# A change to a kernel

A Trainium2 kernel in raw Bass. Each change is traced through the code before it is run; then its result is given, and at the end why.

## The inputs

From the reference program:

~~~python
D_MODEL = 1024
BATCH = 1
SEQ = 1024
DEPTH = 1
DEC_BATCH = 8
DEC_SEQ = 16
PAST_LEN = 512
CHUNK = 64
N_META = 16
EPS = 1e-6
POOL_GROUPS = 4
POOL_WINDOWS = (2, 4, 8, 16)
POOL_GROUP_DIM = D_MODEL // POOL_GROUPS
POOL_WIDTH = POOL_GROUPS * POOL_GROUP_DIM
POOL_STATE = max(POOL_WINDOWS) - 1
N_HEADS = 8
N_KV_HEADS = 2
HEAD_DIM = D_MODEL // N_HEADS
KV_REP = N_HEADS // N_KV_HEADS
Q_WIDTH = N_HEADS * HEAD_DIM
KV_WIDTH = N_KV_HEADS * HEAD_DIM
N_IDX_HEADS = 4
IDX_DIM = 64
IDX_TOPK = 256
IDX_W_SCALE = (N_IDX_HEADS * IDX_DIM) ** -0.5
ATTN_SCALE = HEAD_DIM ** -0.5
QUERY_BLOCK = 128
ROPE_THETA = 500000.0
ROT_FRACTION = 4
IN_WIDTHS = (POOL_WIDTH, Q_WIDTH, KV_WIDTH, KV_WIDTH, N_IDX_HEADS * IDX_DIM, IDX_DIM, N_IDX_HEADS, D_MODEL, D_MODEL)
SPLIT_POINTS = tuple(int(s) for s in np.cumsum(IN_WIDTHS)[:-1])
IN_WIDTH = sum(IN_WIDTHS)
N_EXPERT_GROUPS = 4
EXPERTS_PER_GROUP = 8
N_EXPERTS = N_EXPERT_GROUPS * EXPERTS_PER_GROUP
EXPERT_TOPK = 2
def setup_inputs(seed: int = 0) -> dict:
    key = jax.random.key(seed)
    ks = jax.random.split(key, 22)
    def nrm(k, shape, scale=1.0):
        return jax.random.normal(k, shape, jnp.float32) * scale
    return {
        'x_prompt': nrm(ks[0], (BATCH, SEQ, D_MODEL)),
        'x_sample': nrm(ks[1], (DEC_BATCH, DEC_SEQ, D_MODEL)),
        'cache_k': nrm(ks[2], (DEPTH, DEC_BATCH, N_META + PAST_LEN, N_KV_HEADS, HEAD_DIM)),
        'cache_v': nrm(ks[3], (DEPTH, DEC_BATCH, N_META + PAST_LEN, N_KV_HEADS, HEAD_DIM)),
        'cache_idx_k': nrm(ks[4], (DEPTH, DEC_BATCH, N_META + PAST_LEN, IDX_DIM)),
        'state_pool': nrm(ks[5], (DEPTH, DEC_BATCH, POOL_STATE, POOL_WIDTH)),
        'meta_tokens': nrm(ks[6], (N_META, D_MODEL)),
        'norm_mix_g': 1.0 + nrm(ks[7], (DEPTH, D_MODEL), 0.01),
        'norm_ffn_g': 1.0 + nrm(ks[8], (DEPTH, D_MODEL), 0.01),
        'norm_final_g': 1.0 + nrm(ks[9], (D_MODEL,), 0.01),
        'w_in': nrm(ks[10], (DEPTH, D_MODEL, IN_WIDTH), D_MODEL ** -0.5),
        'w_pool': nrm(ks[11], (DEPTH, POOL_GROUPS, POOL_GROUP_DIM, POOL_GROUP_DIM), POOL_GROUP_DIM ** -0.5),
        'pool_scale': 1.0 + nrm(ks[12], (DEPTH, POOL_WIDTH), 0.01),
        'w_attn_out': nrm(ks[13], (DEPTH, Q_WIDTH, D_MODEL), Q_WIDTH ** -0.5),
        'w_out': nrm(ks[14], (DEPTH, D_MODEL, D_MODEL), D_MODEL ** -0.5),
        'w_router_group': nrm(ks[15], (DEPTH, D_MODEL, N_EXPERT_GROUPS), D_MODEL ** -0.5),
        'b_router_group': nrm(ks[16], (DEPTH, N_EXPERT_GROUPS), 0.01),
        'w_router_expert': nrm(ks[17], (DEPTH, D_MODEL, N_EXPERTS), D_MODEL ** -0.5),
        'b_router_expert': nrm(ks[18], (DEPTH, N_EXPERTS), 0.01),
        'w_expert_gate': nrm(ks[19], (DEPTH, N_EXPERTS, D_MODEL, D_EXPERT), D_MODEL ** -0.5),
        'w_expert_up': nrm(ks[20], (DEPTH, N_EXPERTS, D_MODEL, D_EXPERT), D_MODEL ** -0.5),
        'w_expert_down': nrm(ks[21], (DEPTH, N_EXPERTS, D_EXPERT, D_MODEL), D_EXPERT ** -0.5),
    }
def setup_inputs(seed=0):
    import zlib
    import numpy as np
    out = dict(_drawn_inputs(seed))
    spreads = {}
    factors = {}
    for name, (base, spread) in spreads.items():
        noise = np.random.default_rng([zlib.crc32(name.encode()), seed]).standard_normal(out[name].shape)
        drawn = base * np.exp(spread * noise) if base else spread * noise
        out[name] = jnp.asarray(drawn.astype(out[name].dtype))
    for name, factor in factors.items():
        out[name] = (out[name] * factor).astype(out[name].dtype)
    return out
~~~

## The kernel

This version passes the check below. Parts that the changes do not touch are left out, as marked.

~~~python
import math
from contextlib import ExitStack
import numpy as np
import concourse.bass as bass
from concourse import mybir
F32 = mybir.dt.float32
F32R = mybir.dt.float32r
BF16 = mybir.dt.bfloat16
I32 = mybir.dt.int32
U32 = mybir.dt.uint32
ALU = mybir.AluOpType
ACT = mybir.ActivationFunctionType
AX = mybir.AxisListType
P = 128
D = 1024
KD = D // P
META = 16
# ... lines 18 to 22 left out
NT = NPT + 1
COLS = META + SEQ + DEC_B * DEC_S
TOK = COLS - META
# ... lines 26 to 29 left out
TOPK_P = 256
TOPK_S = (PAST + DEC_S) // 4
CACHE = META + PAST
SK = CACHE + DEC_S
ATTN_SCALE = HD ** -0.5
IDX_SCALE = (IH * ID) ** -0.5
POOL_STATE = 15
C_Z, C_Q, C_KV, C_IDX, C_GA, C_GB = 0, 1024, 2048, 2560, 2884, 3908
IDXW = IH * ID + ID + IH
NE, DE = 32, 128
# ... lines 40 to 45 stand in the diff
FILL = 11
WARM = 5
BETWEEN = -3.2e38
NEG_BIAS = -1.0e30
K_ID, K_ROPE, K_I32, K_I4, K_SI, K_THR = 0, 128, 128 + 480, 640, 644, 645
K_END = K_THR + OVER_J
K_ALL = K_END + P + 4 * NT
def splits(n, most=512):
    k = -(-n // most)
    w = -(-n // (2 * k)) * 2
    return [(c, min(c + w, n)) for c in range(0, n, w)]
def build(nc, a):
    ctx = ExitStack()
    with ctx:
        def sb(name, shape, dt=F32):
            return ctx.enter_context(nc.sbuf_tensor(name, shape, dt))
        def sem(name):
            return ctx.enter_context(nc.semaphore(name))
        def sems(name, n):
            return [sem(f"{name}{i}") for i in range(n)]
        with ExitStack() as heads_hi:
            o_hi = heads_hi.enter_context(nc.sbuf_tensor("o_hi", [P, HEADS, TOK], F32R))
# ... lines 68 to 81 left out
        RQ = sb("region_q", [P, 9216])
# ... lines 83 to 100 left out
        with ExitStack() as heads_lo_s:
            heads_lo_s.enter_context(nc.sbuf_tensor("sample_stats", [P, 16], F32))
            o_lo_s = heads_lo_s.enter_context(nc.sbuf_tensor("o_lo_sample", [P, HEADS, TOK - SEQ], F32R))
# ... lines 104 to 108 left out
        entry = sb("list_entry", [P, NT * 4], I32)
        nbuf_t = sb("nbuf", [P, 1536])
        small = sb("small", [P, 510])
        small_i = sb("small_i", [P, NT * 2 + 3 * NE + 2 + 3], I32)
# ... lines 113 to 133 left out
        RH = sb("region_h", [P, 9344])
# ... lines 135 to 142 left out
        RT = sb("region_t", [P, 11392])
# ... lines 144 to 161 left out
        RW = sb("region_w", [P, 8192])
        def view(r, off, *dims):
            n = int(np.prod(dims))
            v = r[:, off:off + n]
            if len(dims) == 2:
                v = v.rearrange("p (a b) -> p a b", a=dims[0])
            if len(dims) == 3:
                v = v.rearrange("p (a b c) -> p a b c", a=dims[0], b=dims[1])
            return v
# ... lines 171 to 203 left out
        pjunk = sm(3)
        assert sm_at[0] <= 510
        def ints(off, *dims):
            n = int(np.prod(dims))
            v = small_i[:, off:off + n]
            return v if len(dims) == 1 else v.rearrange("p (a b) -> p a b", a=dims[0])
        posi = ints(0, NT, 2)
        heads = ints(2 * NT, NE, 2)
        gidx = ints(2 * NT + 2 * NE, NE)
# ... lines 213 to 218 stand in the diff
        entry_w = entry[:, :].bitcast(F32).rearrange("p (t q w) -> p t q w", t=NT, q=2)
        over_row = nbuf_t[:, 1504:1536].bitcast(I32)
        NX = 5
        xin = [RK[:, 5184 + D * i:5184 + D * (i + 1)] for i in range(4)] + [RQ[:, 4112:5136]]
        gmix = RQ[:, 3088:4112]
        sqj = RQ[:, 5136:5648].bitcast(BF16)
        empty_i = RS[:, 0:2 * NE * TOK // P].bitcast(I32)
        rope_t = RS[:, 768:1024].rearrange("p (q c) -> p q c", q=4)
        rope_i = RQ[:, 8848:9104].rearrange("p (q c) -> p q c", q=4)
# ... lines 228 to 239 left out
        rel = nbuf_t[:, :].rearrange("p (a b) -> p a b", a=NREL)
# ... lines 241 to 248 left out
        qT = view(RQ, 0, HEADS, TOK)
        zT = view(RQ, 0, 2, COLS)
        wa = view(RQ, 2336, SAMPLE0)
        dT = view(RQ, 3376, 2, TOK)
        sg = view(RQ, 5680, 2, TOK)
        za, zb = view(RS, 0, DEC_B, 31), view(RS, 248, DEC_B, 31)
        nbuf = nbuf_t[:, :].rearrange("p (a b) -> p a b", a=6)
        nflat = nbuf_t[:, :]
        wpool = nflat[:, 0:1024].rearrange("p (g k d) -> p g k d", g=2, k=2)
        zs = nflat[:, 1024:1520].rearrange("p (a b c) -> p a b c", a=2, b=DEC_B)
# ... lines 259 to 261 left out
        PBS = [nbuf_t[:, 0:SK], nbuf_t[:, SK:2 * SK]]
        PTC = view(nbuf_t, 2 * SK, REP, CHUNK)
        kTb = view(RH, 0, 3, KVH * SK)
        vb = view(RH, 3 * KVH * SK, 3, 5 * 256)
        zero = RH[:, 7104:7104 + 272]
# ... lines 267 to 270 left out
        sB = view(RT, 8192, 2, TOK)
# ... lines 272 to 292 left out
        y2 = [view(RW, 2048 * i, 2, D) for i in range(4)] + [view(RT, 8704, 2, D)] + [view(RQ, 2048 * i, 2, D) for i in range(4)]
# ... lines 294 to 322 left out
        r_oh = nflat[:, 0:NT * 2 * NE].rearrange("p (t e) -> p t e", t=NT)
        place_iota = nflat[:, 576:576 + P]
        pairs = view(nflat, 576 + P, NT, 4).rearrange("p t (q w) -> p t q w", q=2)
        r_at_place = view(nflat, 740, 2, P)
        r_entry = view(nflat, 996, 2, 2, 2 * NE)
        h2_last = RT[:, 2048:3072]
        r_if = rtile(NT, 2)
        r_rank = rtile(NT, 2)
# ... lines 331 to 333 left out
        f_flag = view(nflat, 0, OVER_J, NE)
        f_cum = view(nflat, NE * OVER_J, NE * OVER_J)
        f_one = view(nflat, 2 * NE * OVER_J, NE * OVER_J)
        f_junk = view(nflat, 3 * NE * OVER_J, NE * OVER_J)
        f_id = view(nflat, 4 * NE * OVER_J, 1)
        bank = [ctx.enter_context(nc.psum_tensor(f"bank{i}", [P, 512], F32)) for i in range(8)]
        uA_d = nc.dram_tensor("gated_pool_scratch", (KD, P, TOK), F32, kind="Internal").ap()
        sB_d = nc.dram_tensor("gate_b_scratch", (KD, P, TOK), F32, kind="Internal").ap()
        h2_d = nc.dram_tensor("ffn_input_scratch", (TOK, D), F32, kind="Internal").ap()
        y_d = nc.dram_tensor("expert_rows_scratch", (2 * TOK, D), F32, kind="Internal").ap()
        list_d = nc.dram_tensor("expert_lists_scratch", (NE * TOK, 2), I32, kind="Internal").ap()
        lists = list_d.rearrange("(s e) w -> s e w", e=NE)
        over_d = nc.dram_tensor("overflow_table_scratch", (32, 1), I32, kind="Internal").ap()
# ... lines 347 to 464 left out
        x_in = sems("token_rows_in", NX)
# ... lines 466 to 472 left out
        stage_in = sems("w_stage_in", 4)
        idx_in = sems("index_weights_or_rows_in", 4)
        def staged(s):
            if 4 <= s < KD:
                return idx_in[s - 4], 16
            return stage_in[s % 4], 16 * (s // 4 + (1 if s < 4 else 0))
        w_hi_done = sem("w_high_done")
        w_lo_done = sem("w_rest_done")
        h_high = sem("h_high")
        ms1_ready = sem("first_mean_square_ready")
        rstd1_ready = sem("first_rstd_ready")
        hn_ready = sem("h_rows_ready")
        hT_done = sem("h_transposed")
# ... lines 486 to 492 stand in the diff
        tr_evac = sem("transposed_evacuated")
        ix_low = sem("index_rests_ready")
        rope_done = sem("rope_done")
        nat_out = sems("nat_out", 6)
        v_out = sem("v_out")
        kic_in = sem("kic_in")
        sc_done = sem("score_done")
        sc_relu = sem("score_relu")
        sc_acc = sem("score_accumulated")
# ... lines 502 to 508 stand in the diff
        u_out = sems("gated_pool_out", 2)
        sb_out = sems("gate_b_out", 2)
        kb_in = sems("cache_in", 3)
        kb_new = sem("cache_new_keys")
        zero_ready = sem("zero_ready")
        qk_high = sem("queries_and_keys_high")
        qk_low = sem("queries_and_keys_rest")
        k_low1 = sem("second_keys_rest")
        a_s = sem("logits_done")
        a_sm = sem("logits_taken")
        a_max = sem("max_ready")
        a_exp = sem("exp_done")
        a_p = sem("probs_ready")
        a_t = sem("probs_transposed")
        a_te = sem("probs_transposed_evacuated")
        a_o = sem("head_output_done")
# ... lines 525 to 531 stand in the diff
        g2_in = sem("gffn_and_place_numbers_in")
        m_high = sem("merged_high")
        m_low = sem("merged_rest")
        o7_done = sem("out_proj_done")
        x2_ready = sem("x2_ready")
        ms_ready = sem("mean_square_ready")
        h2_ready = sem("h2_ready")
        h2_out = sems("h2_out", 2)
        h2_last_out = sem("last_h2_out")
        t7_done = sem("x2_transposed")
# ... lines 542 to 548 left out
        rank_done = sem("rank_done")
        pos_ready = sem("positions_ready")
        gidx_ready = sem("row_indices_ready")
# ... lines 552 to 559 left out
        ew_in = sems("expert_weights_in", NSLOT)
        hg_in = sems("rows_gathered", 3)
# ... lines 562 to 570 left out
        dn_done = sem("down_done")
        y_ready = sem("y_ready")
        y_out = sems("y_out", 3)
        ov_w = sem("over_weights_in")
        ov_c = sem("over_filler_done")
        ov_g = sem("over_indices_ready")
        over_end = sem("over_rows_all_out")
        ov_l = sem("over_list_in")
        ov_h = sem("over_rows_in")
        ov_y = sem("over_y_out")
# ... lines 581 to 586 stand in the diff
        fin_ready = sem("final_ready")
        fin_out = sem("final_out")
        block = ctx.enter_context(nc.Block())
        w_v = a["w_in"].rearrange("(k p) n -> p k n", p=P)
        @block.sync
        def _(sp):
            def load_x(tt):
                c0, rows = tcols(tt)
                if tt >= NX:
                    sp.wait_ge(hT_done, 2 * (tt - NX + 1))
# ... lines 597 to 643 left out
                if b >= 3:
                    sp.wait_ge(a_o, O_AT["s", b - 3, 0] + 1)
                s = b % 3
                v = vb[:, s, :].rearrange("p (j d) -> p j d", j=5)
                kt = kTb[:, s, :].rearrange("p (g n) -> p g n", g=KVH)
                sp.dma_start(kt[:, :, 0:CACHE], a["ckT"][b].rearrange("g d s -> d g s")).then_inc(kb_in[s], 16)
                sp.dma_start(v[:, 0:4, :], a["cv"][b, 0:512, :].rearrange("(j p) d -> p j d", p=P)).then_inc(kb_in[s], 16)
                sp.dma_start(v[0:16, 4, :], a["cv"][b, 512:CACHE, :]).then_inc(kb_in[s], 16)
                sp.dma_start(v[16:32, 4, :], vS[16 * b:16 * b + 16, 9, :]).then_inc(kb_in[s], 16)
# ... lines 653 to 658 stand in the diff
                sp.dma_start(wao_raw[c % 3], a["w_ao"][c].rearrange("p (k n) -> p k n", k=KD)).then_inc(wao_in[c % 3], 16)
            def load_x2(t):
                sp.dma_start(x2[:, t, :], a["xa"][META + P * t:META + P * (t + 1), :]).then_inc(tile_in[t], 16)
            def load_gates(c):
                sp.dma_start(mT[:, :, c, :], uA_d[c, :, :].rearrange("p (t x) -> p t x", x=P)).then_inc(mu_in[c % 2], 16)
                sp.dma_start(sB[:, c % 2, :], sB_d[c, :, :]).then_inc(sbi_in[c % 2], 16)
            sp.wait_ge(a_sm, S_AT[PG[6]])
            load_wao(0)
            for b in range(3, DEC_B):
                cache_in(b)
            sp.wait_ge(a_oe, NG_ALL)
            sp.dma_start(nflat[:, 576:740], a["consts"][:, K_END:K_ALL]).then_inc(g2_in, 16)
            for s in range(2):
                sp.wait_ge(u_out[s], 64)
# ... lines 673 to 678 stand in the diff
            sp.dma_start(wout, w_o).then_inc(wo_in, 16)
            load_x2(0)
            for c in range(2, KD):
                if c + 1 < KD:
                    load_wao(c + 1)
                sp.wait_ge(b6_evac, 3 * (c - 1))
                load_gates(c)
            sp.wait_ge(b6_done, 18)
            for t in range(1, 4):
# ... lines 688 to 716 left out
            sp.dma_start(over_d[31:32, :], over_i[0:1, 1:2]).then_inc(over_out, 16)
            sp.wait_ge(over_out, 32)
            sp.dma_start(over_row[0:1, 0:MAX_OVER], over_d.rearrange("n o -> o n")[:, 0:MAX_OVER]).then_inc(over_in, 16)
            sp.dma_start(over_row[0:1, 31:32], over_d.rearrange("n o -> o n")[:, 31:32]).then_inc(over_in, 16)
            for e in range(NE - NSLOT):
                sp.wait_ge(dn_done, e + 1)
                load_e(e + NSLOT)
            sp.wait_ge(dn_done, NE)
            sp.dma_start(gfin, a["gfin"]).then_inc(gfin_in, 16)
# ... lines 726 to 732 stand in the diff
                dst = a["o_y"][t * P:(t + 1) * P, :] if t < NPT else a["o_ys"]
                sp.dma_start(dst, x2[:, t, :]).then_inc(fin_out, 16)
            sp.wait_ge(fin_out, 16 * NT)
            for s in range(6):
                sp.wait_ge(nat_out[s], out_count(s, N_K))
            sp.wait_ge(v_out, 160)
            for s in range(2):
                sp.wait_ge(pool_out[s], 128)
        @block.tensor
        def _(pe):
# ... lines 743 to 860 left out
            def pool_prod(g):
                pe.wait_ge(win_done, 2 * g + 2)
                pe.wait_ge(wp_in[g % 2], 16 * (g // 2 + 1))
# ... lines 864 to 972 left out
            for st in STEPS[1:]:
# ... lines 974 to 984 left out
                pe.wait_ge(zero_ready, 3)
# ... lines 986 to 1114 left out
            def down(slot, par):
# ... lines 1116 to 1118 left out
                last.then_inc(dn_done, 1)
# ... lines 1120 to 1161 left out
                        for j in range(4):
                            k = 4 * hf + j
                            last = nc.tensor.transpose(bank[4 + hf][:, j * P:(j + 1) * P], hg[:, 0, k * P:(k + 1) * P], ident)
                    last.then_inc(te_done, 1)
                    pe.wait_ge(te_evac, 2 * NE + 1 + it)
                    pe.wait_ge(ov_w, 48 * it + 48)
                    gate_up(0, 0, 0)
                    pe.wait_ge(act_ready, NE + 1 + it)
                    down(0, 0)
# ... lines 1171 to 1177 stand in the diff
                    mm(b, ident, y2[t][:, 1, cs], start=False, stop=False)
                    mm(b, ident, x2[:, t, cs], start=False, stop=True).then_inc(y1_pe, 1)
        @block.scalar
        def _(act):
            cp = nc.scalar.copy
            act.dma_start(ident, a["consts"][:, K_ID:K_ID + P]).then_inc(ident_in, 16)
            act.dma_start(gmix, a["gmix"]).then_inc(g1_in, 16)
            act.dma_start(consts[:, P:K_END], a["consts"][:, P:K_END]).then_inc(const_in, 16)
            def square1(tt):
# ... lines 1187 to 1235 left out
            def evac_tr(key):
# ... lines 1237 to 1257 left out
                elif kind == "qi":
                    act.wait_ge(zero_ready, 1)
# ... lines 1260 to 1450 left out
                act.wait_ge(eexp_in, t + 1)
                nc.scalar.activation(r_ex, r_dv, ACT.Exp).then_inc(eexp_done, 1)
            def merged_upper(t):
                if t >= 2:
                    act.wait_ge(o7_done, 2 * t - 2)
                cp(m_hi[t % 2][:, :, :], mT[:, t, :, :]).then_inc(m_high, 1)
            def wout_upper(hf):
                for k in range(KD):
                    cp(w_out_hi[:, k, hf * 512:(hf + 1) * 512], wout[:, k, hf * 512:(hf + 1) * 512]).then_inc(wao_high, 1)
# ... lines 1460 to 1466 stand in the diff
            wout_upper(1)
            act.wait_ge(b6_evac, 24)
            x2t(0, 0)
            for t in range(1, NT + 1):
                if t + 1 < NT:
                    merged_upper(t + 1)
                if t < NT:
                    norm2(t - 1)
                if t < NT:
# ... lines 1476 to 1506 left out
            def second_half(y):
                act.wait_ge(dn_done, y + 1)
                if y >= 3:
                    act.wait_ge(y_out[y % 3], 16 * (y // 3))
# ... lines 1511 to 1518 left out
            for e in range(NE):
# ... lines 1520 to 1528 left out
                if e >= 2:
                    act.wait_ge(dn_done, e - 1)
# ... lines 1531 to 1567 left out
        def _(dve):
            tt = nc.vector.tensor_tensor
            ts = nc.vector.tensor_scalar
            stt = nc.vector.scalar_tensor_tensor
            dve_n = [0]
            def link(ins):
                dve_n[0] += 1
                ins.then_inc(dve_c, 1)
                dve.wait_ge(dve_c, dve_n[0])
            def h_rows(tt):
# ... lines 1578 to 1580 left out
                stt(out=x, in0=x, scalar=tnrm[0:rows, tt, 1:2], in1=gmix[0:rows, :],
                    op0=ALU.mult, op1=ALU.mult).then_inc(hn_ready, 1)
            def h_rest(tt):
                c0, rows = tcols(tt)
                for hf in range(2):
                    dve.wait_ge(h_high, 2 * tt + hf + 1)
                    nc.vector.tensor_tensor(h_lo[:, 4 * hf:4 * hf + 4, c0:c0 + rows],
                        h_bank(tt, hf)[:, :].rearrange("p (k t) -> p k t", k=4)[:, :, 0:rows],
                        h_hi[:, 4 * hf:4 * hf + 4, c0:c0 + rows].bitcast(F32), ALU.subtract).then_inc(h_ready, 1)
            def split_lo(n, m0, m1):
                wd = PIECES[n][3]
                kk = KD // W_STEPS[n]
                for m in range(m0, m1):
                    s = W_AT[n] + m
                    dve.wait_ge(w_hi_done, s + 1)
                    tt(w_lo(n)[:, kk * m:kk * (m + 1), :], stage(s if s < KD else s % 4, kk, wd),
                       w_hi(n)[:, kk * m:kk * (m + 1), :].bitcast(F32), ALU.subtract).then_inc(w_lo_done, 1)
            def index_rest(tt_):
                for key in IDX_KEYS[tt_]:
# ... lines 1600 to 1602 left out
                    if key[0] == "ki":
                        tt(ki_lo[:, c0:c0 + rows], bk[:, 0:rows], ki_hi[:, c0:c0 + rows].bitcast(F32),
                           ALU.subtract).then_inc(ix_low, 1)
                    else:
                        for u in range(2):
                            mine, other = slice(ID * u, ID * u + ID), slice(ID - ID * u, 2 * ID - ID * u)
                            last = tt(qiS[tt_ - 1][other, u::2, :], bk[mine, 0:256].rearrange("p (j t) -> p j t", j=2),
                                      qiS[tt_ - 1][mine, u::2, :].bitcast(F32), ALU.subtract)
# ... lines 1611 to 1634 left out
            nc.vector.memset(qiB[:, :, :], 0.0).then_inc(zero_ready, 1)
            link(nc.vector.memset(sc_s[:, SK:SK + 4], 3.0e38))
            for s, (i, (c0, c1), h) in enumerate(SCU):
# ... lines 1638 to 1640 left out
                if h == 0:
                    ts(dst, rel[:, s % NREL, 0:c1 - c0], w, None, ALU.mult).then_inc(sc_acc, 1)
                else:
                    dve.wait_ge(sc_acc, s)
                    stt(out=dst, in0=rel[:, s % NREL, 0:c1 - c0], scalar=w, in1=dst,
                        op0=ALU.mult, op1=ALU.add).then_inc(sc_acc, 1)
# ... lines 1647 to 1661 left out
            def bias_of(i):
                if i == 8:
                    ts(sbias[:, :], sc_s[:, 0:SK], BETWEEN, NEG_BIAS, ALU.is_gt, ALU.mult).then_inc(selected, 1)
                    return
                link(ts(sc[i], sc[i], BETWEEN, NEG_BIAS, ALU.is_gt, ALU.mult))
# ... lines 1667 to 1678 left out
            def ttr(x, r):
# ... lines 1680 to 1683 left out
                for m, (c0, c1) in enumerate(ch):
                    n = S_AT[x] + r * len(ch) + m
                    dve.wait_ge(a_s, n + 1)
                    add = sc[i][:, c0:c1] if kind == "p" else zero[:, 0:c1 - c0]
                    nc.vector.tensor_tensor_reduce(out=probs_of(x, r)[:, c0:c1], in0=logits_bank(x, n)[:, 0:c1 - c0], in1=add,
                                                   scale=-ATTN_SCALE, scalar=-MASKED, op0=ALU.add, op1=ALU.min,
# ... lines 1690 to 1694 left out
            def scale(x, r):
# ... lines 1696 to 1698 left out
                ts(p, p, stat(x, r, "inv"), None, ALU.mult).then_inc(a_p, 1)
            def oevac(x):
# ... lines 1701 to 1712 left out
                tt(lo, src, hi.bitcast(F32), ALU.subtract).then_inc(a_oe, 1)
# ... lines 1714 to 1716 left out
            def q_rest(x):
                qh, (hs, ts_), n = q_at(x)
                dve.wait_ge(qk_high, high_at(n))
                tt(o_hi[:, hs, ts_], qT[:, hs, ts_], qh[:, :, :].bitcast(F32), ALU.subtract).then_inc(qk_low, 1)
            q_rest(PG[0])
            for m, (c0, c1) in enumerate(KEY_CHUNKS):
                dve.wait_ge(qk_high, m + 2)
                tt(k_lo[:, 0, c0:c1], kT[:, 0, c0:c1], k_hi_first[m][:, :].bitcast(F32), ALU.subtract).then_inc(qk_low, 1)
# ... lines 1725 to 1731 left out
            nc.vector.memset(zero, 0.0).then_inc(zero_ready, 1)
            nc.vector.memset(PTC[CHUNK:P, :, :], 0.0).then_inc(zero_ready, 1)
            dve.wait_ge(zero_ready, 3)
# ... lines 1735 to 1753 left out
            for c in range(KD):
                dve.wait_ge(sbi_in[c % 2], 16 * (c // 2 + 1))
                dve.wait_ge(mu_in[c % 2], 16 * (c // 2 + 1))
                for j, (c0, c1) in enumerate(TOK3):
# ... lines 1758 to 1761 left out
                    tt(mtmp[:, u % 2, :], bank[u % 4][:, 0:384], sB[:, c % 2, c0:c1], ALU.mult).then_inc(b6_evac, 1)
                    dve.wait_ge(b6_evac, u + 1)
                    part = mT[:, c0 // P:c1 // P, c, :]
                    tt(part, part, mtmp[:, u % 2, :].rearrange("p (t x) -> p t x", x=P), ALU.add).then_inc(m_ready, 1)
            def resid(t, hf):
                dve.wait_ge(tile_in[t], tile_seen[t] + 16)
                dve.wait_ge(o7_done, 2 * t + hf + 1)
                part = x2[:, t, hf * 512:(hf + 1) * 512]
                tt(part, bank[4 + hf][:, :], part, ALU.add).then_inc(x2_ready, 1)
            def h2_of(t):
                dve.wait_ge(rstd_ready, t + 1)
                stt(out=h2[:, t % 2, :], in0=x2[:, t, :], scalar=tnrm[:, t, 1:2], in1=gffn,
                    op0=ALU.mult, op1=ALU.mult).then_inc(h2_ready, 1)
            def route(t):
# ... lines 1776 to 1778 left out
                stt(out=r_lg[:, 0:NG], in0=lg[:, 0:NG], scalar=scale_x, in1=rbias[:, 0:NG], op0=ALU.mult, op1=ALU.add)
                link(stt(out=r_lg[:, 8:8 + NE], in0=lg[:, NG:NG + NE], scalar=scale_x, in1=rbias[:, NG:NG + NE],
                         op0=ALU.mult, op1=ALU.add))
                link(nc.vector.max(r_m8g, r_lg[:, 0:8]))
                ts(r_ngm, r_m8g[:, 0:1], -1.0, None, ALU.mult).then_inc(gexp_in, 1)
                link(nc.vector.max_index(r_i8g, r_m8g, r_lg[:, 0:8]))
                link(nc.vector.tensor_copy(r_gsel, r_i8g[:, 0:1]))
                link(ts(r_mk, iota4, r_gsel, None, ALU.is_equal))
                link(ts(r_mk2, r_mk, 1.0, 3.0e38, ALU.subtract, ALU.mult))
                link(tt(r_em, r_lg[:, 8:8 + NE].rearrange("p (a b) -> p a b", a=NG),
                        r_mk2.unsqueeze(2).to_broadcast([P, NG, EPG]), ALU.add))
                link(nc.vector.max(r_m8e, r_emf))
                link(nc.vector.max_index(r_i8e, r_m8e, r_emf))
                tt(r_dv, r_m8e[:, 1:2], r_m8e[:, 0:1], ALU.subtract).then_inc(eexp_in, 1)
                link(nc.vector.tensor_copy(r_if[:, t, :], r_i8e[:, 0:2]))
                ts(r_oh[:, t, 0:NE], iota32, r_if[:, t, 0:1], None, ALU.is_equal)
                link(ts(r_oh[:, t, NE:2 * NE], iota32, r_if[:, t, 1:2], None, ALU.is_equal))
                link(tt(a_bf[:, t, :], r_oh[:, t, 0:NE], r_oh[:, t, NE:2 * NE], ALU.add))
                tt(onehots[:, t + 1, :], onehots[:, t, :], a_bf[:, t, :], ALU.add).then_inc(hot_ready, 1)
                dve.wait_ge(gexp_done, t + 1)
                dve.wait_ge(eexp_done, t + 1)
                link(ts(r_den, r_ex, 1.0, r_gs, ALU.add, ALU.mult))
                link(nc.vector.reciprocal(pairs[:, t, 0, 1:2], r_den))
                link(tt(pairs[:, t, 1, 1:2], pairs[:, t, 0, 1:2], r_ex, ALU.mult))
                if t >= 2:
                    dve.wait_ge(listed, t - 1)
                for q in range(2):
                    tt(r_entry[:, t % 2, q, :].rearrange("p (e w) -> p e w", w=2),
                       r_oh[:, t, q * NE:(q + 1) * NE].unsqueeze(2).to_broadcast([P, NE, 2]),
                       pairs[:, t, q, :].unsqueeze(1).to_broadcast([P, NE, 2]), ALU.mult)
            def place(t):
                dve.wait_ge(rank_done, t + 1)
                link(nc.vector.tensor_copy(r_rb, bank[t % 2][:, 64:64 + NE]))
                for q in range(2):
                    link(nc.vector.tensor_tensor_reduce(out=r_junk[:, q, :], in0=r_oh[:, t, q * NE:(q + 1) * NE],
                                                        in1=r_rb, scale=1.0, scalar=0.0, op0=ALU.mult, op1=ALU.add,
                                                        accum_out=r_rank[:, t, q:q + 1]))
                if t >= 1:
                    dve.wait_ge(listed, t)
                for q in range(2):
                    last = ts(r_at_place[:, q, :], place_iota, r_rank[:, t, q:q + 1], None, ALU.is_equal)
                last.then_inc(list_ready, 1)
                nc.vector.tensor_copy(entry_w[:, t, :, 1], pairs[:, t, :, 1])
                link(stt(out=r_pos, in0=r_rank[:, t, :], scalar=float(NE), in1=r_if[:, t, :], op0=ALU.mult, op1=ALU.add))
# ... lines 1823 to 1826 left out
            def merged_rest(t):
# ... lines 1828 to 1830 left out
                tt(m_lo[t % 2][:, :, :], mT[:, t, :, :], m_hi[t % 2][:, :, :].bitcast(F32),
                   ALU.subtract).then_inc(m_low, 1)
            merged_rest(0)
            for hf in range(2):
                for k in range(KD):
                    part = slice(hf * 512, (hf + 1) * 512)
                    dve.wait_ge(wao_high, KD * (1 + hf) + k + 1)
                    tt(w_out_lo[:, k, part], wout[:, k, part], w_out_hi[:, k, part].bitcast(F32), ALU.subtract).then_inc(wao_low, 1)
# ... lines 1839 to 1858 left out
            link(ts(heads[:, :, 0], found[:, :, 0], float(SENT), None, ALU.add))
            ts(gidx, heads[:, :, 0], 1, None, ALU.logical_shift_right).then_inc(gidx_ready, 1)
            nc.vector.tensor_copy(pos_w[:, :, 1], found[:, :, 1])
            def overflow_table():
# ... lines 1863 to 1865 left out
                link(tt(f_flag, r_rb.unsqueeze(1).to_broadcast([P, OVER_J, NE]),
                        overthr.unsqueeze(2).to_broadcast([P, OVER_J, NE]), ALU.is_gt))
                link(nc.vector.tensor_tensor_scan(f_cum, f_one, f_flag.rearrange("p a b -> p (a b)"), 0.0, ALU.mult, ALU.add))
                link(ts(f_junk, f_cum, siota, 0.0, ALU.is_le, ALU.add, accum_out=f_id))
                link(nc.vector.tensor_copy(over_i[:, 0:1], f_id))
                nc.vector.tensor_copy(over_i[:, 1:2], f_cum[:, NE * OVER_J - 1:NE * OVER_J]).then_inc(over_ready, 1)
            def act_of(par):
                tt(actT[:, par, :], silu[:, par, :], bank[6 + par][:, P:2 * P], ALU.mult).then_inc(act_ready, 1)
            def expert_lower(e):
                for h, raw in ((0, e_gate(e % NSLOT)), (1, e_up(e % NSLOT))):
                    dve.wait_ge(wao_high, 3 * KD + 2 * e + h + 1)
                    tt(e_rest[e % NSLOT][:, h, :, :], raw, e_high[e % 2][:, h, :, :].bitcast(F32),
                       ALU.subtract).then_inc(wao_low, 1)
            def rows_lower(e):
                for hf in range(2):
                    dve.wait_ge(te_evac, 2 * e + hf + 1)
                    ks = slice(4 * hf, 4 * hf + 4)
                    tt(rowsT_lo[:, e % 2, ks, :], bank[4 + hf][:, :].rearrange("p (k t) -> p k t", k=4),
                       rowsT_hi[:, e % 2, ks, :].bitcast(F32), ALU.subtract).then_inc(rows_low, 1)
            def first_half(y):
                dve.wait_ge(dn_done, y + 1)
# ... lines 1887 to 1893 stand in the diff
            for e in range(NE):
                dve.wait_ge(silu_done, e + 1)
                if e >= 2:
                    dve.wait_ge(act_turned, e - 1)
                tt(act_rows[:, e % 2, :], silu[:, e % 2, :], bank[6 + e % 2][:, P:2 * P], ALU.mult).then_inc(act_ready, 1)
                if e + 1 < NE:
                    rows_lower(e + 1)
                if e >= 1:
                    first_half(e - 1)
# ... lines 1903 to 1906 left out
            for s in range(3):
                dve.wait_ge(y_out[s], 16 * ((NE - s + 2) // 3))
            n_over = dve.value_load(over_row[0:1, 31:32], min_val=0, max_val=MAX_OVER)
            with dve.If(n_over > 0):
                with dve.Fori(0, n_over) as it:
                    dve.wait_ge(ov_l, 16 * it + 16)
                    ts(gidx_o, heads_o[:, 0:1], 1, None, ALU.logical_shift_right).then_inc(ov_g, 1)
                    dve.wait_ge(silu_done, NE + 1 + it)
                    act_of(0)
                    dve.wait_ge(dn_done, NE + 1 + it)
                    ts(ysb[:, 0, 0:512], bank[0][:, :], pos_w_o[:, 1:2], None, ALU.mult)
# ... lines 1918 to 1924 stand in the diff
                dve.wait_ge(frstd_ready, t + 1)
                link(nc.vector.reciprocal(froot[:, t, :], froot[:, t, :]))
                if t % 2 == 0:
                    stt(out=x2[:, t, :], in0=x2[:, t, :], scalar=froot[:, t, :], in1=gfin,
                        op0=ALU.mult, op1=ALU.mult).then_inc(fin_ready, 1)
                    return
                for hf in range(2):
                    cs = slice(hf * 512, (hf + 1) * 512)
                    last = stt(out=x2[:, t, cs], in0=bank[t - 1 + hf][:, :], scalar=froot[:, t, :], in1=gfin[:, cs],
                               op0=ALU.mult, op1=ALU.mult)
# ... lines 1935 to 1944 left out
        def _(pool):
            tt = nc.gpsimd.tensor_tensor
            pool_n = [0]
            def link(ins):
                pool_n[0] += 1
                ins.then_inc(pool_c, 1)
                pool.wait_ge(pool_c, pool_n[0])
            link(nc.gpsimd.memset(mhalf, -0.5))
            link(nc.gpsimd.memset(eps_col, EPS))
            def split_lo(n):
                wd = PIECES[n][3]
                kk = KD // W_STEPS[n]
                for m in range(W_STEPS[n]):
                    s = W_AT[n] + m
                    pool.wait_ge(w_hi_done, s + 1)
                    tt(w_lo(n)[:, kk * m:kk * (m + 1), :], stage(s if s < KD else s % 4, kk, wd),
                       w_hi(n)[:, kk * m:kk * (m + 1), :].bitcast(F32), ALU.subtract).then_inc(w_lo_done, 1)
            def rope(key):
# ... lines 1963 to 1970 left out
                cos = ropec[0:rows, ti, o:o + half].unsqueeze(1).to_broadcast([rows, nh, half])
                sin = ropec[0:rows, ti, o + half:o + 2 * half].unsqueeze(1).to_broadcast([rows, nh, half])
# ... lines 1973 to 1977 left out
                tt(t4[0], x1, cos, ALU.mult)
                tt(t4[1], x2_, sin, ALU.mult)
                tt(t4[2], x2_, cos, ALU.mult)
                link(tt(t4[3], x1, sin, ALU.mult))
                tt(x1, t4[0], t4[1], ALU.subtract)
                last = tt(x2_, t4[2], t4[3], ALU.add)
# ... lines 1984 to 1998 left out
            def rstd(nrm, t, rows=P):
                link(nc.gpsimd.tensor_scalar(nrm[0:rows, t, 1:2], nrm[0:rows, t, 0:1], EPS, None, ALU.add))
# ... lines 2001 to 2025 left out
            link(tt(wrout, wrout, gffnT.unsqueeze(2).to_broadcast([P, KD, NG + NE]), ALU.mult))
            pool.wait_ge(sc_acc, len(SCU))
            link(nc.gpsimd.memset(empty_i, SENT))
# ... lines 2029 to 2034 left out
            def state_in(zi):
                pool.dma_start(zs[:, zi % 2, :, 0:15],
                               a["stateT"][:, zi * P:(zi + 1) * P, :].rearrange("b p s -> p b s")).then_inc(st_in[zi % 2], 16)
            for g in range(2):
                pool.dma_start(wpool[:, g, :, :], a["w_pool"][g].rearrange("(k p) d -> p k d", p=P)).then_inc(wp_in[g], 16)
                state_in(g)
            def windows(g, cc):
                zi = 2 * g + cc
                pool.wait_ge(pj_evac, U["z", g, (cc, 2)] + 1)
                pool.wait_ge(st_in[cc], 16 * (g + 1))
# ... lines 2045 to 2049 left out
                for lv in range(g + 1):
# ... lines 2051 to 2053 left out
                    tt(nxt[:, lo:SAMPLE0], cur[:, lo:SAMPLE0], cur[:, lo - sh:SAMPLE0 - sh], ALU.add)
                    link(tt(nxt_s[:, :, lo:31], cur_s[:, :, lo:31], cur_s[:, :, lo - sh:31 - sh], ALU.add))
                    cur, cur_s = nxt, nxt_s
                inv = 1.0 / (2 << g)
                dst_s = dT[:, cc, SEQ:TOK].rearrange("p (b s) -> p b s", b=DEC_B)
                nc.gpsimd.tensor_scalar(cur[:, META:SAMPLE0], cur[:, META:SAMPLE0], inv, None, ALU.mult)
                link(nc.gpsimd.tensor_scalar(cur_s[:, :, 15:31], cur_s[:, :, 15:31], inv, None, ALU.mult))
                tt(dT[:, cc, 0:SEQ], cur[:, META:SAMPLE0], z[:, META:SAMPLE0], ALU.subtract)
                tt(dst_s, cur_s[:, :, 15:31], z_s[:, :, 15:31], ALU.subtract).then_inc(win_done, 1)
# ... lines 2063 to 2067 left out
            def gate_mult(g):
                for cc in range(2):
                    c = 2 * g + cc
                    pool.wait_ge(pj_evac, U["pool", g, (cc, 2)] + 1)
                    u = zT[:, cc, 0:TOK]
                    tt(u, u, sg[:, cc, :], ALU.mult).then_inc(u_done, 1)
                    pool.wait_ge(u_done, c + 1)
                    pool.dma_start(uA_d[c, :, :], u).then_inc(u_out[cc], 16)
                if g < 2:
                    pool.dma_start(wpool[:, g, :, :], a["w_pool"][g + 2].rearrange("(k p) d -> p k d", p=P)).then_inc(wp_in[g], 16)
# ... lines 2078 to 2109 left out
            for m, (c0, c1) in enumerate(KEY_CHUNKS):
                pool.wait_ge(qk_high, 3 + m + 2)
                tt(k_lo[:, 1, c0:c1], kT[:, 1, c0:c1], k_hi[:, 1, c0:c1].bitcast(F32), ALU.subtract).then_inc(k_low1, 1)
# ... lines 2113 to 2116 left out
            for c in range(KD):
                pool.wait_ge(wao_high, c + 1)
                tt(wao_lo[c % 3][:, :, :], wao_raw[c % 3], wao_hi[c % 3][:, :, :].bitcast(F32), ALU.subtract).then_inc(wao_low, 1)
            def list_out(t):
                pool.wait_ge(pos_ready, t + 1)
                for q in range(2):
                    pool.indirect_dma_start(out=list_d, in_=entries[:, t, q, :], in_offset=None,
                                            out_offset=bass.IndirectOffsetOnAxis(ap=posi[:, t, q:q + 1], axis=0)
                                            ).then_inc(scattered, 16)
            for t in range(NT):
# ... lines 2127 to 2130 left out
                if t == NT - 1:
                    pool.wait_ge(x2_ready, 2 * NT)
                    tt(h2_last, x2[:, t, :], gffn, ALU.mult).then_inc(h2_scaled, 1)
                pool.wait_ge(ms_ready, t + 1)
                rstd(tnrm, t).then_inc(rstd_ready, 1)
            list_out(NT - 2)
            def gather(dst, idx, s):
                pool.indirect_dma_start(out=dst, out_offset=None, in_=h2_d,
                                        in_offset=bass.IndirectOffsetOnAxis(ap=idx, axis=0),
                                        bounds_check=TOK - 1, oob_is_err=False).then_inc(s, 16)
# ... lines 2141 to 2149 stand in the diff
                gather(hg[:, e, :], gidx[:, e:e + 1], hg_in[e])
            list_out(NT - 1)
            for e in range(NE + 1):
                if e + 3 < NE:
                    pool.wait_ge(te_done, 2 * (e + 1))
                    gather(hg[:, e % 3, :], gidx[:, e + 3:e + 4], hg_in[e % 3])
                if e >= 1:
                    y = e - 1
# ... lines 2158 to 2163 stand in the diff
            with pool.If(n_over > 0):
                pool.wait_ge(dn_done, NE)
                with pool.Fori(0, n_over) as it:
                    code = pool.value_load(over_row[0:1, bass.ds(it, 1)], min_val=0, max_val=NE * OVER_J - 1)
                    ex = pool.snap(code % NE, min_val=0, max_val=NE - 1)
                    row = pool.snap((code // NE) * (P * NE - NE) + code + P * NE, min_val=0, max_val=NE * (TOK - P) + NE - 1)
                    for o, src in ((0, a["wg"]), (1024, a["wu"])):
                        pool.dma_start(eslot[0][:, o:o + 1024], src[bass.ds(ex, 1), :, :].rearrange("o p c -> p (o c)")).then_inc(ov_w, 16)
                    pool.dma_start(e_down(0), a["wd"][bass.ds(ex, 1), :, :].rearrange("o p f -> p (o f)")).then_inc(ov_w, 16)
                    pool.dma_start(heads_o[:, :], list_d[bass.ds(row, P, NE), :],
                                   allow_slow_non_contiguous=True).then_inc(ov_l, 16)
                    pool.wait_ge(ov_g, it + 1)
                    tt(pjunk[:, 0:1], mhalf, mhalf, ALU.add).then_inc(ov_c, 1)
                    gather(hg[:, 0, :], gidx_o[:, 0:1], ov_h)
                    pool.wait_ge(y_ready, NE + 1 + it)
                    tt(pjunk[:, 1:2], mhalf, mhalf, ALU.add).then_inc(ov_c, 1)
                    scatter(ysb[:, 0, :], heads_o[:, 0:1], ov_y)
# ... lines 2181 to 2186 stand in the diff
    c = np.zeros((P, K_ALL), np.float32)
    c[:, K_ID:K_ID + P] = np.eye(P)
    for t, p in enumerate(pos):
        col = 0
        for rot in (HD // 4, ID // 4):
            half = rot // 2
            inv = np.exp(np.float32(-math.log(500000.0)) * np.arange(half, dtype=np.float32) * np.float32(2.0 / rot))
            ang = p.astype(np.float32)[:, None] * inv.astype(np.float32)[None, :]
            at = K_ROPE + 48 * t + col
# ... lines 2196 to 2214 left out
    c[:, K_END + P:].reshape(P, NT, 2, 2)[:, :, :, 0] = entry[:, :, :, 0] - SENT
    return c, b, entry.reshape(P, NT * 4)
def kernel(**inp):
# ... lines 2218 to 2222 left out
    arrays = {
        "xa": np.concatenate([f["meta_tokens"], xp, xs], axis=0),
# ... lines 2225 to 2233 left out
        "wrout": np.concatenate([f["w_router_group"][0], f["w_router_expert"][0]], axis=1),
# ... lines 2235 to 2263 left out
~~~

## The check

Each version is built for the chip and then run in the instruction-level simulator with its race detector on. The run must end, and the outputs must be finite and agree with the reference within bounds. A version can fail by a data race, a semaphore race, a deadlock, NaN or inf, wrong values, a read of memory that it has not written, or a refusal by the build. The simulator fills memory that was never written with NaN and refuses most reads of bytes that still belong to an earlier tile. The race detector takes semaphore waits and drains, with what follows from them, as order. Queue order serves between TensorE's matmuls and transposes, except in the row-tile case below; on another engine it does not order a compute instruction's write after an earlier compute instruction's read, whatever the distance. It also counts as data races, when nothing orders them, two engines on one PSUM bank and 32-partition quadrant, reads included; two matmuls from different row tiles of one tiling mode into one bank and quadrant; and two Pool instructions in which different Q7 cores both read or both write the same 16 partitions, the cores being counted from each operand's start partition. A wait on an engine's compute instruction covers its earlier compute instructions. Most reads of SBUF or PSUM bytes last written under another tensor's name are refused, padding included.

## Change 1, to the kernel above

~~~diff
--- before.py
+++ after.py
@@ -40,6 +40,8 @@
 NG, EPG = 4, 8
 MAX_OVER = 2 * TOK // P
 OVER_J = TOK // P - 1
+E_LATE = 26
+T_EARLY = 5
 SENT = 4096
 MASKED = -3.0e38
 TAKEN = -3.4e38
@@ -213,6 +215,8 @@
         over_i = ints(2 * NT + 3 * NE, 2)
         heads_o = ints(2 * NT + 3 * NE + 2, 2)
         gidx_o = ints(2 * NT + 3 * NE + 4, 1)
+        early_rows, late_rows = (nbuf_t[:, 1424 + 2 * (NT - T_EARLY) * q:1424 + 2 * (NT - T_EARLY) * (q + 1)].bitcast(I32)
+                                 .rearrange("p (t q) -> p t q", q=2) for q in range(2))
         entries = entry[:, :].rearrange("p (t q w) -> p t q w", t=NT, q=2)
         pos_w = small_i[:, 2 * NT:2 * NT + 2 * NE].bitcast(F32).rearrange("p (e w) -> p e w", e=NE)
         pos_w_o = small_i[:, 2 * NT + 3 * NE + 2:2 * NT + 3 * NE + 4].bitcast(F32)
@@ -486,7 +490,7 @@
         wao_in = sems("w_attn_out_in", 3)
         wao_high = sem("late_w_high")
         wao_low = sem("late_w_rest")
-        wp_in = sems("w_pool_in", 2)
+        wp_in = sems("w_pool_or_result_rows_in", 2)
         pj_done = sem("proj_done")
         pj_evac = sem("proj_evacuated")
         tr_done = sem("transposed")
@@ -502,7 +506,7 @@
         selected = sem("selected")
         dve_c = sem("dve_chain")
         pool_c = sem("pool_chain")
-        st_in = sems("pool_state_in", 2)
+        st_in = sems("pool_state_or_result_rows_in", 2)
         win_done = sem("windows_done")
         pool_out = sems("pool_rows_out", 2)
         u_done = sem("gated_pool_done")
@@ -525,7 +529,7 @@
         a_oe = sem("head_output_evacuated")
         mu_in = sems("gated_pool_in", 2)
         sbi_in = sems("gate_b_in", 2)
-        wo_in = sem("w_out_in")
+        wo_in = sem("expert_rows_cleared_or_w_out_in")
         b6_done = sem("attn_out_done")
         b6_evac = sem("attn_out_evacuated")
         m_ready = sem("merged_ready")
@@ -581,6 +585,8 @@
         gfin_in = sem("gfin_in")
         tile_in = x_in + idx_in
         tile_seen = [32] * NX + [16] * 4
+        y2_in = [(tile_in[t], tile_seen[t] + 32) for t in range(T_EARLY)]
+        y2_in += [(st_in[0], 64 + 64), (st_in[1], 64 + 64), (wp_in[0], 32 + 64), (wp_in[1], 32 + 64)]
         y1_done = sem("row_sum_done")
         y1_pe = sem("row_sum_by_pe")
         fms_ready = sem("final_mean_square_ready")
@@ -653,6 +659,9 @@
             sp.wait_ge(pj_done, NU)
             for b in range(3):
                 cache_in(b)
+            sp.wait_ge(zero_ready, 3)
+            sp.dma_start(y_d.rearrange("(p n) (q d) -> p (n q) d", p=P, d=256),
+                         zero[:, 0:256].unsqueeze(1).to_broadcast([P, 8 * TOK // P, 256])).then_inc(wo_in, 16)
             def load_wao(c):
                 if c >= 3:
                     sp.wait_ge(b6_done, 3 * (c - 2))
@@ -673,6 +682,7 @@
                 sp.wait_ge(sb_out[s], 64)
             load_wao(1)
             load_wao(2)
+            sp.wait_ge(wo_in, 16)
             for c in range(2):
                 load_gates(c)
             w_o = a["w_out"].rearrange("(k p) n -> p k n", p=P)
@@ -726,7 +736,7 @@
             for s in range(3):
                 sp.wait_ge(y_out[s], 16 * ((NE - s + 2) // 3))
             sp.wait_ge(over_end, 1)
-            for t in range(NT):
+            for t in range(T_EARLY):
                 sp.dma_start(y2[t], y_d[2 * P * t:2 * P * (t + 1), :].rearrange("(p q) d -> p q d", q=2)).then_inc(tile_in[t], 16)
             for t in range(NT):
                 sp.wait_ge(fin_ready, t + 1)
@@ -1171,7 +1181,7 @@
             for i in range(FILL):
                 mm(bank[7][:, :], ident, consts[:, 0:512], start=True, stop=True)
             for t in range(1, NT, 2):
-                pe.wait_ge(tile_in[t], tile_seen[t] + 32)
+                pe.wait_ge(*y2_in[t])
                 for hf in range(2):
                     b, cs = bank[t - hf][:, :], slice((1 - hf) * 512, (2 - hf) * 512)
                     mm(b, ident, y2[t][:, 0, cs], start=True, stop=False)
@@ -1460,7 +1470,7 @@
             act.wait_ge(b6_done, 24)
             act.wait_ge(m_ready, 22)
             merged_upper(0)
-            act.wait_ge(wo_in, 16)
+            act.wait_ge(wo_in, 32)
             wout_upper(0)
             act.wait_ge(m_ready, 24)
             merged_upper(1)
@@ -1887,7 +1897,18 @@
                 if y >= 3:
                     dve.wait_ge(y_out[y % 3], 16 * (y // 3))
                 ts(ysb[:, y % 3, 0:512], bank[2 * (y % 2)][:, :], pos_w[:, y, 1:2], None, ALU.mult).then_inc(y_ready, 1)
+            def row_lists():
+                nt = NT - T_EARLY
+                late_e, late_r = view(nflat, 1424 + 4 * nt, nt, 2), view(nflat, 1424 + 6 * nt, nt, 2)
+                row = pairs[:, T_EARLY:NT, :, 0]
+                ts(late_e, r_if[:, T_EARLY:NT, :], float(E_LATE), float(SENT), ALU.is_ge, ALU.mult)
+                link(ts(late_r, r_rank[:, T_EARLY:NT, :], float(P), float(SENT), ALU.is_ge, ALU.mult))
+                link(tt(late_e, late_e, late_r, ALU.max))
+                link(ts(late_r, row, 2.0 * SENT, None, ALU.add))
+                link(stt(out=early_rows, in0=late_e, scalar=float(SENT), in1=row, op0=ALU.add, op1=ALU.add))
+                tt(late_rows, late_r, late_e, ALU.subtract).then_inc(gidx_ready, 1)
             expert_lower(0)
+            row_lists()
             overflow_table()
             rows_lower(0)
             expert_lower(1)
@@ -1918,7 +1939,7 @@
                     ts(ysb[:, 0, 512:1024], bank[1][:, :], pos_w_o[:, 1:2], None, ALU.mult).then_inc(y_ready, 1)
             dve.wait_ge(gfin_in, 16)
             def combine(t):
-                dve.wait_ge(tile_in[t], tile_seen[t] + 32)
+                dve.wait_ge(*y2_in[t])
                 link(tt(x2[:, t, :], y2[t][:, 0, :], x2[:, t, :], ALU.add))
                 tt(x2[:, t, :], y2[t][:, 1, :], x2[:, t, :], ALU.add).then_inc(y1_done, 1)
             def final(t):
@@ -2141,9 +2162,15 @@
             def scatter(src, idx, s):
                 pool.indirect_dma_start(out=y_d, out_offset=bass.IndirectOffsetOnAxis(ap=idx, axis=0), in_=src,
                                         in_offset=None, bounds_check=2 * TOK - 1, oob_is_err=False).then_inc(s, 16)
+            def rows_back(t, rows):
+                for q in range(2):
+                    pool.indirect_dma_start(out=y2[t][:, q, :], out_offset=None, in_=y_d,
+                                            in_offset=bass.IndirectOffsetOnAxis(ap=rows[:, t - T_EARLY, q:q + 1], axis=0),
+                                            bounds_check=2 * TOK - 1, oob_is_err=False).then_inc(y2_in[t][0], 16)
             pool.wait_ge(o7_done, 2 * NT)
             for s in range(2):
                 pool.wait_ge(h2_out[s], 16 * (NT // 2))
+            pool.wait_ge(wo_in, 16)
             pool.wait_ge(h2_last_out, 16)
             pool.wait_ge(gidx_ready, 1)
             for e in range(3):
@@ -2158,6 +2185,13 @@
                     pool.wait_ge(y_ready, y + 1)
                     pool.wait_ge(y_act, y + 1)
                     scatter(ysb[:, y % 3, :], heads[:, y, 0:1], y_out[y % 3])
+                    if y >= NE - (NT - T_EARLY) - 1 and y < NE - 1:
+                        if y == NE - (NT - T_EARLY) - 1:
+                            pool.wait_ge(gidx_ready, 2)
+                            pool.wait_ge(dn_done, y + 1)
+                            for s in range(3):
+                                pool.wait_ge(y_out[s], 16 * ((E_LATE - s + 2) // 3))
+                        rows_back(T_EARLY + y - (NE - (NT - T_EARLY) - 1), early_rows)
             pool.wait_ge(over_in, 32)
             n_over = pool.value_load(over_row[0:1, 31:32], min_val=0, max_val=MAX_OVER)
             pool.wait_ge(scattered, 16 * 2 * NT)
@@ -2181,6 +2215,10 @@
                     pool.wait_ge(ov_y, 16 * it + 16)
                     pool.wait_ge(ov_c, 2 * it + 2)
             nc.gpsimd.memset(pjunk[:, 2:3], 0.0).then_inc(over_end, 1)
+            for s in range(3):
+                pool.wait_ge(y_out[s], 16 * ((NE - s + 2) // 3))
+            for t in range(T_EARLY, NT):
+                rows_back(t, late_rows)
 def _constants():
     pos = [np.arange(META)] + [META + P * i + np.arange(P) for i in range(NPT)]
     pos += [CACHE + np.tile(np.arange(DEC_S), DEC_B)]
~~~

### Trace

1. Hunks in order.
- Constants `E_LATE = 26`, `T_EARLY = 5`.
- `early_rows`, `late_rows`: int32 views of `nbuf_t` from column 1424.
- `wp_in`, `st_in`, `wo_in` get new names and new uses.
- `y2_in` gives a (semaphore, value) pair per tile.
- SP clears `y_d` from `zero` with `wo_in` +16, and waits `wo_in` 16 before `load_gates`.
- SP reloads only tiles 0 to 4.
- PE and DVE wait on `y2_in[t]`.
- ACT waits `wo_in` 32.
- DVE gains `row_lists()`, which increments `gidx_ready` a second time.
- Pool gains `rows_back`, a `wo_in` wait, early gathers at y = 27 to 30, and late gathers at the end.

2. Shape of the clear. TOK = 1024 + 128 = 1152, so `y_d` has 2304 rows, 18 per partition. `(n q)` is 18 * 4 = 72, and `8 * TOK // P` = 72. n steps 1024 and q steps 256, so the two merge. The source repeats 256 of the 272 columns of `zero` with step 0. The Trainium skill's DMA page warns about a repeated destination but lets a source repeat. Descriptors: 128 * 72 / 16 = 576 per engine, far below 65,535.

3. Is `zero` filled in time? `zero_ready` gets one increment each from `qiB`, `zero` and `PTC`, three in all, and SP waits for 3. Could SP stall for ever? The `cache_in` loads 0 to 2 are already issued, and in printed order the DVE memsets follow `q_rest` and the key rests, which wait on `qk_high`. No printed wait before the memsets needs a later SP load.

4. Is `zero` overwritten while the DMA still reads it? It is RH 7104 to 7376. `load_gates` writes `mT`, whose base is left out; SP now waits `wo_in` 16 before the first `load_gates`. `load_wao(0..2)` precede that wait, but their buffers are also left out. No printed line shows a write to those columns that escapes the wait.

5. `wo_in` counts. The clear gives 16; `wout` is issued only after SP has seen 16, so mixed increments cannot meet that wait. ACT's 32 means both are complete. Pool's 16 can only come from the clear and stands before the first scatter, so clear and scatter writes are ordered.

6. Columns of the lists. nt = 4, eight columns per list: early 1424:1432, late 1432:1440, `late_e` 1440:1448, `late_r` 1448:1456. `over_row` starts at 1504. `r_entry` ends at 996 + 256 = 1252; f_* views end at 1025. The base of `rtile` is left out, so whether `r_rb` or another temporary reaches 1424 cannot be formed. `pairs` is 704:740, and `f_one` 512:768 covers it, so order matters: `row_lists()` is called before `overflow_table()`, whose scan uses `f_one`. The line that fills `f_one` is not printed.

7. Values. `pairs[..., 0]` is entry - 4096, with entry = 2 * token + q, since `gidx` is the head shifted right by one. For expert 3, rank 10: `late_e` = 0, so early = 0 + 4096 + entry - 4096 = entry, and late = entry + 4096, out of bounds. For expert 27: `late_e` = 4096, early = entry + 4096, late = entry. Rank 130 gives the same through the max. `bounds_check` is 2303, and entry + 4096 always exceeds it. Each destination row is thus fetched exactly once. The reload's `(p q)` layout also puts row 2 * (128t + p) + q in `y2[t][p, q]`, which agrees.

8. Order on DVE inside `row_lists`. The first `ts` is unlinked, but the `link` on the second waits on a later instruction of the same engine and covers it. The max is linked before `late_r` is rewritten; that rewrite and the `stt` are linked; the last `tt` carries the increment. `gidx_ready` becomes 2 only here, and Pool waits for 2 before the early gathers. Operands are all [P, 4, 2] in SBUF, int32 out from fp32, which VectorE converts.

9. Early gather order against scatters. At y = 27 Pool waits `y_out[s]` for (28 - s) // 3: 9, 9, 8, that is 144, 144, 128. Experts 0, 3..24 are nine; 1..25 nine; 2..23 eight. Could scatter 27 fill in for 24 on `y_out[0]`? DVE's `first_half(27)` waits `y_out[0]` 144 before `y_ready` 28, and Pool issues scatter 27 after that. Scatter 26 likewise follows `y_out[2]` 128. Scatter 28 is not issued yet. So all experts below 26 have landed.

10. Do early reads meet scatters 26 to 31 in flight? Only rows of experts below 26 are in bounds, and each result row belongs to one expert, so the addresses differ. Scatters to `y_d` of neighbouring experts already overlap in flight, with three semaphores, on disjoint rows; a judgement by named rows finds nothing.

11. Early and late gathers into one `y2[t]`. Pool does not wait on the early gather's own semaphore before the late one is issued. If skipped rows counted as writes, the two would need an order. By step 7 the written rows are disjoint, so no byte is written twice. How a skipped row is recorded is not shown.

12. Semaphore totals for tiles 5 to 8. `st_in` gets four state loads each, 64, then two early and two late gathers, 64: target 128. `wp_in` gets two loads each, 32, then 64: target 96. PE and DVE wait for full totals, so partial completions do not release them. Tiles 0 to 4 keep the old value, and SP still supplies it.

13. Destination columns. `y2[5..8]` are RQ 0:8192 in steps of 2048. Formerly they were written after `over_end`; now from y = 27, with experts 28 to 31 unfinished. At the first gather `dn_done` is 28; at y = 28, `y_ready` 29 stands behind `dn_done` 29. Whether `eslot`, `hg` or `ysb` lie in RQ stands in left-out lines, as does NSLOT. `eslot[0]` would matter again in the overflow loop. The deciding lines are left out; no printed line places an expert buffer there.

14. Late gathers. Pool has passed the overflow loop, where it waits `ov_y` per trip, and then waits all of `y_out`: 11, 11, 10 scatters, matching (34 - s) // 3. All of `y_d` is final. The skipped rows of the early pass are then filled, so `combine` reads no unwritten byte. `combine` waits `y2_in`, and these gathers wait on nothing that `combine` supplies: no cycle.

15. Weighing. Counts, indices and waits agree everywhere they are printed. The riskiest new access is the early gather into RQ with two passes over one tile; its source is closed by `pool.wait_ge(y_out[s], 16 * ((E_LATE - s + 2) // 3))`, and its rows by the disjoint lists. The remaining doubt is the unprinted placement in RQ and of `rtile`; a race would be the likeliest failure. The forecast is a pass.

Verdict before the run: it passes the check (chance of passing: 66 in 100).

### Result

The version passed the check. It also gave the right result on a Trainium2 chip.

## Why change 1 passed

A near version failed with a data race:

~~~text
RaceCondition: Single-core race (core 0)
WRITE(nbuf) without proper synchronization with prior op READ(nbuf) which is DVE instruction #1693, but this WRITE is only synchronized with DVE instructions through #1692.
Prior Instruction I-13636 : DVE TensorScalarPtr wait:S[dve_chain]>=771 out=[dt.int32@nbuf_set+1424:[[1536, 128], [1, 8]]] in=[dt.float32@nbuf_set+1440:[[1536, 128], [1, 8]], 4096, dt.float32@nbuf_set+724:[[1536, 128], [2, 8]]] op0=AluOpType.add reverse0=False op1=AluOpType.add reverse1=False apply_transpose=False is_tensor_scalar_addr=False is_scalar_tensor_tensor=True is_tensor_tensor_scan=False negate_second_output=False 
[cut]
~~~

From that version to this one (the hunks that bear on the fault; 10 others are left out):

~~~diff
--- before.py
+++ after.py
@@ -1901,5 +1906,5 @@
                 link(tt(late_e, late_e, late_r, ALU.max))
                 link(ts(late_r, row, 2.0 * SENT, None, ALU.add))
-                stt(out=early_rows, in0=late_e, scalar=float(SENT), in1=row, op0=ALU.add, op1=ALU.add)
+                link(stt(out=early_rows, in0=late_e, scalar=float(SENT), in1=row, op0=ALU.add, op1=ALU.add))
                 tt(late_rows, late_r, late_e, ALU.subtract).then_inc(gidx_ready, 1)
             expert_lower(0)
~~~

The fragile place is the last two instructions of `row_lists()`. The `stt` that makes `early_rows` reads part of `pairs` (`nbuf_t` columns 704 to 740), from column 724 on, and `overflow_table()`, called next, uses `f_one` over columns 512 to 768.

The near version issued that `stt` without `link`. Its message names it as the earlier read (`out` at 1424, `in` at 1440 and 724) and says the later write is ordered only through #1692, the linked `ts` before it. The writer is cut. A write to `f_one` after the call is likely; its filling line is not printed. The write of `late_rows` covers 1432 to 1440 and touches neither input, so it is not the writer.

If the cut writer is on DVE too, as the call order suggests, the deciding rule is the check's: outside TensorE, queue order does not order a compute instruction's write after an earlier compute instruction's read, whatever the distance. `link(stt(out=early_rows, ...))` makes DVE wait for the `stt` before anything later. The last `tt` stays unlinked, but it touches only 1432 to 1456, outside the printed `f_*` views.

The passing version differs from the near one in other hunks too, but those are left out as not bearing on the fault; the one shown adds the order behind that `stt`. Whether the missing wait would harm a chip was not run.

The trace in hindsight. Step 8 decided it: "that rewrite and the `stt` are linked" names the wait the near version lacked. Step 6 found the overlap of `pairs` with `f_one`, but closed it with call order ("`row_lists()` is called before `overflow_table()`"), which for a write after a read needs the wait; the two steps were never joined. Steps 4, 6, 11 and 13 rested on things not shown: the bases of `mT` and `rtile`, the record of skipped gather rows, and the expert buffers in RQ. The check's pass and the right chip result leave no failure from these in this version. Step 15 ranked the gather into RQ above the DVE scratch reuse, where the near version broke.

To carry over. When new VectorE code reads scratch that a following routine reuses under another view, check that a completion wait covers the last read before the first overwrite; call order on the same engine does not close it for this checker.
